# A change to a kernel

A Trainium2 kernel in Tile. Each change is traced through the code before it is run; then its result is given, and at the end why.

## The inputs

From the reference program:

~~~python
D_MODEL = 1024
BATCH = 1
SEQ = 512
DEPTH = 2
GRID_W = 64
CTX_LEN = 256
HEAD_DIM = 64
N_Q_HEADS = 8
N_KV_HEADS = 2
Q_PER_KV = N_Q_HEADS // N_KV_HEADS
ATTN_WIDTH = N_Q_HEADS * HEAD_DIM
KV_WIDTH = N_KV_HEADS * HEAD_DIM
WINDOW = 128
BLOCK = 128
ROPE_BASE = 10000.0
POOL_WINDOWS = (2, 4, 8, 16)
POOL_GROUP = 64
POOL_WIDTH = POOL_GROUP * len(POOL_WINDOWS)
CONV_WIDTH = 256
CONV_K = 31
N_BRANCH = 3
SPLIT_POOL = POOL_WIDTH
SPLIT_Q = SPLIT_POOL + ATTN_WIDTH
SPLIT_K = SPLIT_Q + KV_WIDTH
SPLIT_V = SPLIT_K + KV_WIDTH
SPLIT_CONV = SPLIT_V + 2 * CONV_WIDTH
IN_WIDTH = SPLIT_CONV + N_BRANCH * D_MODEL
D_FF = 4 * D_MODEL
ALPHA = (2 * DEPTH) ** 0.25
BETA = (8 * DEPTH) ** -0.25
LN_EPS = 1e-5
NEG = -1e30
kernel_name = "hybrid_pool_swa_conformer_deepnorm_dit"
_drawn_inputs = setup_inputs
def setup_inputs(seed: int = 0) -> dict:
    key = jax.random.key(seed)
    ks = jax.random.split(key, 32)
    f = jnp.float32
    D = D_MODEL
    def nrm(k, shape, s):
        return jax.random.normal(k, shape, f) * s
    return {
        "x": nrm(ks[0], (BATCH, SEQ, D), 1.0),
        "c": nrm(ks[1], (BATCH, D), 1.0),
        "ctx": nrm(ks[2], (BATCH, CTX_LEN, D), 1.0),
        "c_ctx": nrm(ks[3], (D,), 1.0),
        "w_mod": nrm(ks[4], (DEPTH, D, 6 * D), 0.5 * D ** -0.5),
        "b_mod": nrm(ks[5], (DEPTH, 6 * D), 0.02),
        "w_in": nrm(ks[6], (DEPTH, D, IN_WIDTH), D ** -0.5),
        "b_in": nrm(ks[7], (DEPTH, IN_WIDTH), 0.02),
        "pool_w": nrm(ks[8], (DEPTH, len(POOL_WINDOWS), POOL_GROUP, POOL_GROUP), POOL_GROUP ** -0.5),
        "pool_scale": 1.0 + nrm(ks[9], (DEPTH, POOL_WIDTH), 0.02),
        "w_pool_out": nrm(ks[10], (DEPTH, POOL_WIDTH, D), POOL_WIDTH ** -0.5),
        "attn_sink": nrm(ks[11], (DEPTH, N_Q_HEADS), 0.5),
        "w_attn_out": nrm(ks[12], (DEPTH, ATTN_WIDTH, D), ATTN_WIDTH ** -0.5),
        "conv_w": nrm(ks[13], (DEPTH, CONV_K, CONV_WIDTH), CONV_K ** -0.5),
        "conv_b": nrm(ks[14], (DEPTH, CONV_WIDTH), 0.02),
        "conv_ln_g": 1.0 + nrm(ks[15], (DEPTH, CONV_WIDTH), 0.02),
        "conv_ln_b": nrm(ks[16], (DEPTH, CONV_WIDTH), 0.02),
        "w_conv_out": nrm(ks[17], (DEPTH, CONV_WIDTH, D), CONV_WIDTH ** -0.5),
        "w_out": nrm(ks[18], (DEPTH, D, D), BETA * D ** -0.5),
        "ln1_g": 1.0 + nrm(ks[19], (DEPTH, D), 0.02),
        "ln1_b": nrm(ks[20], (DEPTH, D), 0.02),
        "w_mlp1": nrm(ks[21], (DEPTH, D, D_FF), D ** -0.5),
        "b_mlp1": nrm(ks[22], (DEPTH, D_FF), 0.02),
        "w_mlp2": nrm(ks[23], (DEPTH, D_FF, D), BETA * D_FF ** -0.5),
        "b_mlp2": nrm(ks[24], (DEPTH, D), 0.02),
        "ln2_g": 1.0 + nrm(ks[25], (DEPTH, D), 0.02),
        "ln2_b": nrm(ks[26], (DEPTH, D), 0.02),
    }
def setup_inputs(seed=0):
    import zlib
    import numpy as np
    out = dict(_drawn_inputs(seed))
    spreads = {}
    factors = {'ctx': 8.0,
     'c_ctx': 4.197,
     'b_mod': 3.352,
     'b_in': 8.0,
     'pool_scale': 8.0,
     'attn_sink': 8.0,
     'w_attn_out': 2.76,
     'conv_b': 8.0,
     'conv_ln_g': 8.0,
     'conv_ln_b': 8.0,
     'b_mlp1': 8.0,
     'b_mlp2': 8.0}
    for name, (base, spread) in spreads.items():
        noise = np.random.default_rng([zlib.crc32(name.encode()), seed]).standard_normal(out[name].shape)
        drawn = base * np.exp(spread * noise) if base else spread * noise
        out[name] = __import__('jax').numpy.asarray(drawn.astype(out[name].dtype))
    for name, factor in factors.items():
        out[name] = (out[name] * factor).astype(out[name].dtype)
    return out
~~~

## The kernel

This version passes the check below. Parts that the changes do not touch are left out, as marked.

~~~python
import math
from contextlib import ExitStack
import numpy as np
import concourse.bass as bass
import concourse.tile as tile
from concourse import mybir
from concourse._compat import with_exitstack
F32 = mybir.dt.float32
F32R = mybir.dt.float32r
AF = mybir.ActivationFunctionType
ALU = mybir.AluOpType
AX = mybir.AxisListType
PSUM = bass.MemoryType.PSUM
DRAM = bass.MemoryType.DRAM
P = 128
D = 1024
KD = D // P
TL, TC = 512, 256
TA = TL + TC
DEPTH = 2
NH, NKV, HD = 8, 2, 64
SCALE = HD ** -0.5
ALPHA = (2 * DEPTH) ** 0.25
EPS = 1e-5
NEG = -1e30
CK = 31
HALO = CK // 2
PADP = 8
RW = TL + 2 * HALO
RB = 6
NIN = 36
NF = 32
GRP = 4
NGRP = NF // GRP
NRING = 6
NEXTRA = 4
T_POOL, T_Q, T_K, T_V, T_A, T_B, T_G = 0, 2, 6, 7, 8, 10, 12
POOL_W = (2, 4, 8, 16)
SHUF = [(i + 16) % 32 for i in range(32)]
@with_exitstack
def backbone(ctx: ExitStack, tc: tile.TileContext, I: dict, out: bass.AP):
    nc = tc.nc
    V, S, G, T = nc.vector, nc.scalar, nc.gpsimd, nc.tensor
    cst = ctx.enter_context(tc.tile_pool(name="cst", bufs=1))
    ab = ctx.enter_context(tc.tile_pool(name="ab", bufs=1))
    dram = ctx.enter_context(tc.tile_pool(name="dram", bufs=1, space=DRAM))
    psa = ctx.enter_context(tc.tile_pool(name="psa", bufs=4, space=PSUM))
    cnt = {"n": 0}
    def uid(s):
        cnt["n"] += 1
        return f"{s}_{cnt['n']}"
    def bank(pool=None):
        return (pool or psa).tile([P, 512], F32, tag="ps", name=uid("ps"))
    def load(pool, ap, tag, **kw):
        t = pool.tile(list(ap.shape), F32, tag=tag, name=uid(tag), **kw)
        nc.sync.dma_start(out=t, in_=ap)
        return t
    ident = load(cst, I["ident"], "ident")
    idr = cst.tile([P, P], F32R, tag="idr", name="idr")
    V.tensor_copy(idr, ident)
    mhalf = cst.tile([P, 8], F32, tag="mhalf", name="mhalf")
    V.memset(mhalf, -0.5)
    sc = cst.tile([P, KD, 32], F32, tag="sc", name="sc")
    AB = [
        [ab.tile([P, KD, TA], F32R, tag=f"{n}{h}", name=f"act{n}{h}") for h in "hl"]
        for n in "ab"
    ]
    wp = ctx.enter_context(tc.tile_pool(name="wp", bufs=NRING))
    ring = {"n": 0, "lo": 0, "extra": None}
    def raw():
        return wp.tile([P, 512], F32, tag="raw", name=uid("raw"), bufs=6)
    def weight_unit(ap):
        r = raw()
        nc.sync.dma_start(out=r, in_=ap)
        n = NRING + (NEXTRA if ring["extra"] else 0)
        pool = wp if ring["n"] % n < NRING else ring["extra"]
        ring["n"] += 1
        wh = pool.tile([P, 512], F32R, tag="wh", name=uid("wh"))
        wl = pool.tile([P, 512], F32R, tag="wl", name=uid("wl"))
        S.copy(wh, r)
        ring["lo"] += 1
        e = V if ring["lo"] % 3 == 0 else G
        e.tensor_tensor(out=wl, in0=r, in1=wh[:].bitcast(F32), op=ALU.subtract)
        return wh, wl
    def weight_a(ap):
        u = [weight_unit(ap[:, c:c + 512]) for c in range(0, ap.shape[1], 512)]
        def at(hl, k):
            return u[k // 4][hl][:, (k % 4) * P:(k % 4 + 1) * P]
        return at
    def mm_a(w, x, ks, outs, w0=0):
        for n, k in enumerate(ks):
            first, last = n == 0, n == len(ks) - 1
            for hl, xs in ((0, (0, 1)), (1, (0,))):
                for xi in xs:
                    for ps, sl in outs:
                        T.matmul(ps, w(hl, w0 + n), x[xi][:, k, sl],
                                 start=(first and hl == 0 and xi == 0),
                                 stop=(last and hl == 1))
    def mm_b(ps, x, k0, n, tsl, w):
        for k in range(n):
            wh, wl = w[k]
            T.matmul(ps, x[0][:, k0 + k, tsl], wh, start=(k == 0), stop=False)
            T.matmul(ps, x[0][:, k0 + k, tsl], wl, start=False, stop=False)
            T.matmul(ps, x[1][:, k0 + k, tsl], wh, start=False, stop=(k == n - 1))
    modT = {}
    grow = {}
    def mod_steps(i, s, pool):
        ps = bank(pool)
# ... lines 109 to 121 left out
        if s in (2, 5):
            d = dram.tile([2, D], F32, tag=f"g{i}{s}", name=uid("gd"))
# ... lines 124 to 126 left out
        else:
            for h in range(2):
                T.transpose(ps[:, 256 + h * P:256 + (h + 1) * P], row[:, h * P:(h + 1) * P], ident)
            m = cst.tile([P, 2, 4, 2], F32, tag=f"mT{i % 2}{s}", name=uid("mT"))
# ... lines 131 to 137 left out
    def mod_section(i, s, pool=None):
        for _ in mod_steps(i, s, pool):
            pass
    LS, CS = slice(0, TL), slice(TL, TA)
    def split(hi, lo, src, eh, el):
        if eh is S:
            S.copy(hi, src)
        else:
            eh.tensor_copy(hi, src)
        el.tensor_tensor(out=lo, in0=src, in1=hi.bitcast(F32), op=ALU.subtract)
    def stats(pool, n):
        return pool.tile([P, n, 6], F32, tag="st", name=uid("st"), bufs=6)
    def ln_finish(pool, st):
        mv = pool.tile([P, 2], F32, tag="mv", name=uid("mv"), bufs=6)
        V.bn_aggr(mv, st)
        rs = pool.tile([P, 3], F32, tag="rs", name=uid("rs"), bufs=6)
        V.tensor_scalar(out=rs[:, 0:1], in0=mv[:, 1:2], scalar1=EPS, scalar2=None, op0=ALU.add)
        G.tensor_tensor(out=rs[:, 1:2], in0=rs[:, 0:1], in1=mhalf[:, 0:1], op=ALU.pow)
        V.scalar_tensor_tensor(out=rs[:, 2:3], in0=mv[:, 0:1], scalar=-1.0, in1=rs[:, 1:2],
                               op0=ALU.mult, op1=ALU.mult)
        return mv[:, 0:1], rs[:, 1:2], rs[:, 2:3]
    def normalise(pool, xt, nt):
        st = stats(pool, 2)
        for h in range(2):
            V.bn_stats(st[:, h, :], xt[:, h * 512:(h + 1) * 512])
        mu, rs, nmr = ln_finish(pool, st)
        V.tensor_scalar(out=nt[:, 0:512], in0=xt[:, 0:512], scalar1=mu, scalar2=rs,
                        op0=ALU.subtract, op1=ALU.mult)
        S.activation(nt[:, 512:1024], xt[:, 512:1024], AF.Identity, bias=nmr, scale=rs)
    def modulate(pool, nt, i, s, st, dst, tt):
        sh, scl = modT[i, s][:, st, :], modT[i, s + 1][:, st, :]
        for h in range(2):
            ps = bank()
            for k in range(4):
                kk = 4 * h + k
                T.transpose(ps[:, k * P:(k + 1) * P], nt[:, kk * P:(kk + 1) * P], ident)
            hf = pool.tile([P, 4, P], F32, tag="hf", name=uid("hf"), bufs=2)
            for k in range(4):
                kk = 4 * h + k
                src = ps[:, k * P:(k + 1) * P]
                if k % 2 == 0:
                    V.tensor_scalar(out=hf[:, k, :], in0=src, scalar1=scl[:, kk:kk + 1],
                                    scalar2=sh[:, kk:kk + 1], op0=ALU.mult, op1=ALU.add)
                else:
                    S.activation(hf[:, k, :], src, AF.Identity, bias=sh[:, kk:kk + 1],
                                 scale=scl[:, kk:kk + 1])
            sl = (slice(None), slice(4 * h, 4 * h + 4), slice(tt * P, (tt + 1) * P))
            split(dst[0][sl], dst[1][sl], hf[:, :, :], S, G)
    def conv_branch(pool, i, j, cvec, ps_a, ps_b, b_in, st, dst):
        n = TL if st == 0 else TC
        sg = pool.tile([P, RW], F32, tag="t", name=uid("sgb"), bufs=RB)
        S.activation(sg[:, :n], ps_b, AF.Sigmoid, bias=b_in[:, T_B + j:T_B + j + 1])
        gl = pool.tile([P, RW], F32, tag="t", name=uid("gl"), bufs=RB)[:, :n + 2 * HALO]
        G.memset(gl[:, 0:HALO], 0.0)
        G.memset(gl[:, HALO + n:], 0.0)
        V.scalar_tensor_tensor(out=gl[:, HALO:HALO + n], in0=ps_a,
                               scalar=b_in[:, T_A + j:T_A + j + 1], in1=sg[:, :n],
                               op0=ALU.add, op1=ALU.mult)
        acc = pool.tile([P, n], F32, tag=f"ca{st}", name=uid("ca"), bufs=2)
        V.tensor_scalar(out=acc, in0=gl[:, 0:n], scalar1=cvec[:, j, 0:1], scalar2=cvec[:, j, 31:32],
                        op0=ALU.mult, op1=ALU.add)
        for k in range(1, CK):
            V.scalar_tensor_tensor(out=acc, in0=gl[:, k:k + n], scalar=cvec[:, j, k:k + 1],
                                   in1=acc, op0=ALU.mult, op1=ALU.add)
        return acc
    def conv_norm(pool, cvec, accs, st, dst):
        n = TL if st == 0 else TC
        base = 0 if st == 0 else TL
        for b0 in range(0, n, 256):
            pts = [bank() for _ in range(2)]
            for q in range(2):
                c0 = b0 + q * P
                pt = bank()
                for j in range(2):
                    T.transpose(pt[:, j * P:(j + 1) * P], accs[j][:, c0:c0 + P], ident)
                sb = stats(pool, 1)
                V.bn_stats(sb[:, 0, :], pt[:, 0:256])
                mu, rs, _ = ln_finish(pool, sb)
                nt = pool.tile([P, RW], F32, tag="t", name=uid("cn"), bufs=RB)[:, :256]
                V.tensor_scalar(out=nt, in0=pt[:, 0:256], scalar1=mu, scalar2=rs,
                                op0=ALU.subtract, op1=ALU.mult)
                for j in range(2):
                    T.transpose(pts[j][:, q * P:(q + 1) * P], nt[:, j * P:(j + 1) * P], ident)
            for j in range(2):
                g, b = cvec[:, j, 32:33], cvec[:, j, 33:34]
                y = pool.tile([P, RW], F32, tag="t", name=uid("cy"), bufs=RB)[:, :256]
                V.tensor_scalar(out=y, in0=pts[j][:, 0:256], scalar1=g, scalar2=b,
                                op0=ALU.mult, op1=ALU.add)
                sg = pool.tile([P, RW], F32, tag="t", name=uid("cs"), bufs=RB)[:, :256]
                S.activation(sg, y, AF.Sigmoid)
                V.tensor_mul(y, y, sg)
                sl = (slice(None), 2 + j, slice(base + b0, base + b0 + 256))
                split(dst[0][sl], dst[1][sl], y[:, :], S, G)
    def pool_branch(pool, j, ps, b_in, inv, st, dst):
        n = TL if st == 0 else TC
        base = 0 if st == 0 else TL
        w = n + 2 * PADP
        up = pool.tile([P, RW], F32, tag="t", name=uid("up"), bufs=RB)[:, :w]
        G.memset(up[:, 0:PADP], 0.0)
        G.memset(up[:, PADP + n:], 0.0)
        S.activation(up[:, PADP:PADP + n], ps, AF.Identity, bias=b_in[:, T_POOL + j:T_POOL + j + 1])
        prev, lvl = up, 0
        s = {}
        for lvl in range(1, 2 * j + 3):
            o = 1 << (lvl - 1)
            t = pool.tile([P, RW], F32, tag="t", name=uid("pw"), bufs=RB)[:, :w]
            r0 = 64 if lvl == 2 * j + 2 else 0
            lo = o // 2
            hi_ = o - lo if o == 1 else lo
            if o == 1:
                a, b = prev[r0:, 0:w - 1], prev[r0:, 1:w]
                G.tensor_tensor(out=t[r0:, 1:w], in0=a, in1=b, op=ALU.add)
                valid = (1, w)
            else:
                v0, v1 = valid
                a, b = prev[r0:, v0:v1 - 2 * lo], prev[r0:, v0 + 2 * lo:v1]
                G.tensor_tensor(out=t[r0:, v0 + lo:v1 - lo], in0=a, in1=b, op=ALU.add)
                valid = (v0 + lo, v1 - lo)
            s[lvl] = t
            prev = t
        d = pool.tile([P, RW], F32, tag="t", name=uid("pd"), bufs=RB)[:, :n]
        for h in range(2):
            lvl = 2 * j + 1 + h
            r = slice(64 * h, 64 * h + 64)
            t = s[lvl]
            V.scalar_tensor_tensor(out=d[r, :], in0=t[r, PADP:PADP + n], scalar=1.0 / (1 << lvl),
                                   in1=up[r, PADP:PADP + n], op0=ALU.mult, op1=ALU.subtract)
            for e, c in ((0, 0), (1, n - 8)):
                V.tensor_mul(d[r, c:c + 8], t[r, PADP + c:PADP + c + 8], inv[r, j, e * 8:e * 8 + 8])
                V.tensor_sub(d[r, c:c + 8], d[r, c:c + 8], up[r, PADP + c:PADP + c + 8])
        sl = (slice(None), 4 + j, slice(base, base + n))
        split(dst[0][sl], dst[1][sl], d[:, :], S, G)
    def rope(pool, qf, cs):
        sh = pool.tile([P, TL], F32, tag="rs1", name=uid("rsh"), bufs=1)
        V.stream_shuffle(out=sh, in_=qf[:, LS], mask=SHUF)
        G.tensor_tensor(out=sh, in0=sh, in1=cs[:, 1, :], op=ALU.mult)
        V.tensor_mul(qf[:, LS], qf[:, LS], cs[:, 0, :])
        V.tensor_add(qf[:, LS], qf[:, LS], sh)
    def softmax_pv(pool, pp, g, heads, Pt, nk, vtiles, negm, sums, V_, sink, dst, qsl):
        es = pp.tile([P, 4], F32, tag="es", name=uid("es"), bufs=2)
# ... lines 278 to 284 left out
        for n, vt in enumerate(vtiles):
# ... lines 286 to 288 left out
            ph = pp.tile([P, 512], F32R, tag="pth", name=uid("pth"), bufs=2)
            pl = pp.tile([P, 512], F32R, tag="ptl", name=uid("ptl"), bufs=2)
# ... lines 291 to 295 left out
        t1 = pp.tile([64, 4, P], F32, tag="t1", name=uid("t1"), bufs=1)
        S.copy(t1, po[64:128, :].rearrange("p (a q) -> p a q", a=4))
        ot = pp.tile([P, 2, P], F32, tag="ot", name=uid("ot"), bufs=2)
# ... lines 299 to 301 left out
        sl = (slice(None), slice(4 + 2 * g, 6 + 2 * g), qsl)
        split(dst[0][sl], dst[1][sl], ot[:, :, :], S, V)
    def attn_ctx(pool, pp, pss, g, nb, Q, KH, KL, V_, nsink, sink, dst):
        qsl = slice(TL + nb * P, TL + (nb + 1) * P)
        s = pss.tile([P, 1024], F32, tag="S", name=uid("S"))
        for a in range(4):
            o = s[:, a * 256:(a + 1) * 256]
            T.matmul(o, Q[a][:, qsl], KH[g][:, CS], start=True, stop=False)
            T.matmul(o, Q[a][:, qsl], KL[g][:, CS], start=False, stop=True)
        negm = pp.tile([P, 4], F32, tag="ngm", name=uid("ngm"), bufs=2)
        mx = pp.tile([P, 4], F32, tag="mx", name=uid("mx"), bufs=2)
        V.tensor_reduce(out=mx, in_=s.rearrange("p (a k) -> p a k", a=4), axis=AX.X, op=ALU.max)
        V.scalar_tensor_tensor(out=negm, in0=mx, scalar=-SCALE, in1=nsink[:, 4 * g:4 * g + 4],
                               op0=ALU.mult, op1=ALU.min)
        sums = pp.tile([P, 4], F32, tag="sums", name=uid("sums"), bufs=2)
        Pt = []
        for a in range(4):
            p = pp.tile([P, 640], F32, tag="P", name=uid("P"), bufs=4)
            S.activation(p[:, :256], s[:, a * 256:(a + 1) * 256], AF.Exp, bias=negm[:, a:a + 1],
                         scale=SCALE, accum_out=sums[:, a:a + 1])
            Pt.append(p[:, :256])
        softmax_pv(pool, pp, g, None, Pt, 256, [4, 5], negm, sums, V_, sink, dst, qsl)
    def attn_lat(pool, pp, pss, g, n, Q, KH, KL, V_, nsink, sink, dst, masks):
# ... lines 325 to 329 left out
        negm = pp.tile([P, 4], F32, tag="ngm", name=uid("ngm"), bufs=2)
        mx = pp.tile([P, 4], F32, tag="mx", name=uid("mx"), bufs=2)
        sums = pp.tile([P, 4], F32, tag="sums", name=uid("sums"), bufs=2)
        Pt = []
        for a in range(4):
            s = pss.tile([P, 1024], F32, tag="S", name=uid("S"))
# ... lines 336 to 348 left out
            V.scalar_tensor_tensor(out=negm[:, a:a + 1], in0=mx[:, a:a + 1], scalar=-SCALE,
                                   in1=nsink[:, 4 * g + a:4 * g + a + 1], op0=ALU.mult, op1=ALU.min)
            p = pp.tile([P, 640], F32, tag="P", name=uid("P"), bufs=4)
            S.activation(p[:, :nk], o, AF.Exp, bias=negm[:, a:a + 1], scale=SCALE,
                         accum_out=sums[:, a:a + 1])
            Pt.append(p[:, :nk])
        softmax_pv(pool, pp, g, None, Pt, nk, list(range(t0, t1 + 1)) + [4, 5], negm, sums, V_, sink,
                   dst, qsl)
    def w_phase(i, A, B, has_ctx, fill):
        outs_all = [(0, LS), (1, CS)] if has_ctx else [(0, LS)]
        W = TA if has_ctx else TL
        with ExitStack() as ph:
            sm = ph.enter_context(tc.tile_pool(name=f"smW{i}", bufs=1, reuse_waits="tile"))
            b_in = load(sm, I["b_in"][i], "b_in")
            cvec = load(sm, I["cvec"][i], "cvec")
            inv = load(sm, I["inv"], "inv")
            psc = load(sm, I["psc"][i], "psc")
            sink = load(sm, I["sink"][i], "sink")
            nsink = sm.tile([P, NH], F32, tag="nsink", name=uid("nsink"))
            V.tensor_scalar(out=nsink, in0=sink, scalar1=-1.0, scalar2=None, op0=ALU.mult)
            bg = sm.tile([P, 3 * KD], F32, tag="bg", name=uid("bg"))
            V.tensor_scalar(out=bg, in0=b_in[:, T_G:], scalar1=0.5, scalar2=None, op0=ALU.mult)
            mg = ph.enter_context(tc.tile_pool(name=f"mg{i}", bufs=3, reuse_waits="tile"))
            sgd = [dram.tile([P, W], F32, tag=f"sg{i}{m}", name=uid("sgd")) for m in range(KD)]
            mfd = [dram.tile([P, W], F32, tag=f"mf{i}{m}", name=uid("mfd")) for m in range(KD)]
            def proj(t, both):
                w = weight_a(I["win"][i, t])
                o = [(bank()[:, :TL], LS)]
                if both:
                    o.append((bank()[:, :TC], CS))
                mm_a(w, A, range(KD), o)
                return [x[0] for x in o]
            def gate(m, b):
                t = KD * b + m
                g = mg.tile([P, W], F32, tag="sg", name=uid("sg"))
                for ps, sl in zip(proj(T_G + t, has_ctx), (LS, CS)):
                    S.activation(g[:, sl], ps, AF.Tanh, bias=bg[:, t:t + 1], scale=0.5)
                return g
            def branch(w, ks, w0, g):
                o = [(bank()[:, :sl.stop - sl.start], sl) for _, sl in outs_all]
                mm_a(w, B, ks, o, w0)
                for ps, sl in o:
                    V.scalar_tensor_tensor(out=g[:, sl], in0=g[:, sl], scalar=1.0, in1=ps,
                                           op0=ALU.add, op1=ALU.mult)
            with ExitStack() as mix:
                kv = mix.enter_context(tc.tile_pool(name=f"kv{i}", bufs=1, reuse_waits="tile"))
                pss = mix.enter_context(tc.tile_pool(name=f"pss{i}", bufs=2, space=PSUM, reuse_waits="tile"))
                cs = load(kv, I["cs"], "cs")
                masks = kv.tile([P, 2, P], F32R, tag="masks", name=uid("masks"))
                KH = [kv.tile([P, TA], F32R, tag=f"kh{g}", name=uid("kh")) for g in range(NKV)]
                KL = [kv.tile([P, TA], F32R, tag=f"kl{g}", name=uid("kl")) for g in range(NKV)]
                V_ = kv.tile([P, 6, NKV, P], F32R, tag="V", name=uid("V"))
                def evac(ps, t):
                    qf = kv.tile([P, TA], F32, tag="qf", name=uid("qf"))
                    for st, p_ in enumerate(ps):
                        sl = (LS, CS)[st]
                        S.activation(qf[:, sl], p_, AF.Identity, bias=b_in[:, t:t + 1])
                    return qf
                def queries(g):
                    Q = [kv.tile([P, W], F32R, tag=f"q{a}", name=uid("q")) for a in range(4)]
                    for jj in range(2):
                        t = T_Q + 2 * g + jj
                        qf = evac(proj(t, has_ctx), t)
                        rope(kv, qf, cs)
                        for par in range(2):
                            r = slice(64 * par, 64 * par + 64)
                            ro = slice(64 - 64 * par, 128 - 64 * par)
                            q = Q[2 * jj + par]
                            V.tensor_copy(q[r, :W], qf[r, :W])
                            V.tensor_tensor(out=q[ro, :W], in0=qf[r, :W], in1=q[r, :W].bitcast(F32),
                                            op=ALU.subtract)
                    return Q
                with ExitStack() as t12:
                    cp = t12.enter_context(tc.tile_pool(name=f"cp{i}", bufs=1, reuse_waits="tile"))
                    mraw = load(cp, I["masks"], "mraw")
                    V.tensor_copy(masks, mraw)
                    accs = {0: [], 1: []}
                    for j in range(2):
                        pa = proj(T_A + j, has_ctx)
                        pb = proj(T_B + j, has_ctx)
                        for st in range(len(pa)):
                            accs[st].append(conv_branch(cp, i, j, cvec, pa[st], pb[st], b_in, st, B))
                    for j in range(2):
                        pu = proj(T_POOL + j, has_ctx)
                        for st in range(len(pu)):
                            pool_branch(cp, j, pu[st], b_in, inv, st, B)
                    for j in range(2):
                        pw = load(cp, I["poolw"][i, j], "pw")
                        pwh = cp.tile([P, P], F32R, tag="pwh", name=uid("pwh"))
                        pwl = cp.tile([P, P], F32R, tag="pwl", name=uid("pwl"))
                        split(pwh[:, :], pwl[:, :], pw[:, :], S, V)
                        for st, sl in outs_all:
                            n = TL if st == 0 else TC
                            ps = bank()[:, :n]
                            x = (B[0][:, 4 + j, sl], B[1][:, 4 + j, sl])
                            T.matmul(ps, pwh, x[0], start=True, stop=False)
                            T.matmul(ps, pwh, x[1], start=False, stop=False)
                            T.matmul(ps, pwl, x[0], start=False, stop=True)
                            y = cp.tile([P, RW], F32, tag="t", name=uid("py"), bufs=RB)
                            S.activation(y[:, :n], ps, AF.Identity, scale=psc[:, j:j + 1])
                            split(B[0][:, j, sl], B[1][:, j, sl], y[:, :n], V, G)
                    kf = evac(proj(T_K, True), T_K)
                    rope(kv, kf, cs)
                    for g in range(NKV):
# ... lines 453 to 455 left out
                        for r2 in (0, 64):
                            V.tensor_tensor(out=KL[g][r2:r2 + 64, :], in0=kf[r, :],
                                            in1=KH[g][r, :].bitcast(F32), op=ALU.subtract)
                    vf = evac(proj(T_V, True), T_V)
                    for t0 in (0, 4):
                        nt = 4 if t0 == 0 else 2
                        pt = bank()
                        for t in range(nt):
                            T.transpose(pt[:, t * P:(t + 1) * P], vf[:, (t0 + t) * P:(t0 + t + 1) * P], ident)
# ... lines 465 to 467 left out
                            S.copy(vh, src[:, :, g, :])
                            V.tensor_tensor(out=vl, in0=src[:, :, g, :], in1=vh.bitcast(F32), op=ALU.subtract)
                    Q = queries(0)
                    for st, _ in outs_all:
                        conv_norm(cp, cvec, accs[st], st, B)
                pp = mix.enter_context(tc.tile_pool(name=f"pp{i}", bufs=1, reuse_waits="tile"))
                def attend(g, Q):
                    for n in range(4):
                        attn_lat(kv, pp, pss, g, n, Q, KH, KL, V_, nsink, sink, B, masks)
                    if has_ctx:
                        for nb in range(2):
                            attn_ctx(kv, pp, pss, g, nb, Q, KH, KL, V_, nsink, sink, B)
                attend(0, Q)
                for m in range(KD):
                    nc.sync.dma_start(out=sgd[m], in_=gate(m, 1))
                attend(1, queries(1))
                for m in range(KD):
                    w = weight_a(I["wbr"][i, m][:, 0:4 * P])
                    d = []
                    for n, b in enumerate((0, 2)):
                        g = gate(m, b)
                        branch(w, (2 * n, 2 * n + 1), 2 * n, g)
                        d.append(g)
                    G.tensor_tensor(out=d[0], in0=d[0], in1=d[1], op=ALU.add)
                    nc.sync.dma_start(out=mfd[m], in_=d[0])
                fill()
            fin = ph.enter_context(tc.tile_pool(name=f"fin{i}", bufs=3, reuse_waits="tile"))
            for m in range(KD):
                w = weight_a(I["wbr"][i, m][:, 4 * P:8 * P])
                g = fin.tile([P, W], F32, tag="g", name=uid("fg"))
                nc.sync.dma_start(out=g, in_=sgd[m])
                d = fin.tile([P, W], F32, tag="d", name=uid("fd"))
                nc.sync.dma_start(out=d, in_=mfd[m])
                branch(w, (4, 5, 6, 7), 0, g)
                V.tensor_add(d, d, g)
                split(A[0][:, m, :W], A[1][:, m, :W], d[:, :], S, G)
    xres = {}
    def m_phase(i, A, B, has_ctx, last, todo):
        NT = 6 if has_ctx else 4
        with ExitStack() as ph:
            wx = ph.enter_context(tc.tile_pool(name=f"wx{i}", bufs=NEXTRA, reuse_waits="tile"))
            sm = ph.enter_context(tc.tile_pool(name=f"smM{i}", bufs=1, reuse_waits="tile"))
            psb = ph.enter_context(tc.tile_pool(name=f"psbM{i}", bufs=3, space=PSUM, reuse_waits="tile"))
            psm = ph.enter_context(tc.tile_pool(name=f"psmM{i}", bufs=1, space=PSUM, reuse_waits="tile"))
            ring["extra"] = wx
            b1 = load(sm, I["b1"][i], "b1")
            def fillers():
                for a in todo:
                    yield from mod_steps(*a, psm)
            filler = fillers()
            def fill(n):
                for _ in range(n):
                    next(filler, None)
            def bcast(ap, name):
                t = sm.tile([P, D], F32, tag="bc", name=uid(name), bufs=4)
                nc.sync.dma_start(out=t, in_=ap.partition_broadcast(P))
                return t
            def rows(tag):
                return [sm.tile([P, D], F32, tag="R", name=uid(tag), bufs=NT) for _ in range(NT)]
            def half(src, h):
                t = sm.tile([P, 512], F32, tag="xh", name=uid("xh"), bufs=2)
                nc.sync.dma_start(out=t, in_=src[:, h * 512:(h + 1) * 512])
                return t
            def post(y, st, lng, lnb):
                mu, rs, nmr = ln_finish(sm, st)
                for h in range(2):
                    sl = slice(h * 512, h * 512 + 512)
                    S.activation(y[:, sl], y[:, sl], AF.Identity, bias=nmr, scale=rs)
                    V.tensor_mul(y[:, sl], y[:, sl], lng[:, sl])
                    G.tensor_tensor(out=y[:, sl], in0=y[:, sl], in1=lnb[:, sl], op=ALU.add)
            def norm_mod(y, li, s, tt):
                nt = sm.tile([P, D], F32, tag="nt", name=uid("nt"), bufs=1)
                normalise(sm, y, nt)
                modulate(sm, nt, li, s, tt // 4, B, tt)
            gb = [bcast(grow[i, 2][st], "g1") for st in range(2 if has_ctx else 1)]
            lng, lnb = bcast(I["ln1_g"][i], "lng"), bcast(I["ln1_b"][i], "lnb")
            R = rows("R")
            sts = [stats(sm, 2) for _ in range(NT)]
            x1d = [dram.tile([P, D], F32, tag=f"x1_{i}_{tt}", name=uid("x1d")) for tt in range(NT)]
            for h in range(2):
                ws = [weight_unit(I["wout"][i, h, k]) for k in range(KD)]
                hs = slice(h * 512, (h + 1) * 512)
                for tt in range(NT):
                    xh = half(xres[tt], h)
                    ps = bank(psb)
                    mm_b(ps, A, 0, KD, slice(tt * P, (tt + 1) * P), ws)
                    V.scalar_tensor_tensor(out=R[tt][:, hs], in0=ps, scalar=0.5, in1=gb[tt // 4][:, hs],
                                           op0=ALU.mult, op1=ALU.mult)
                    V.scalar_tensor_tensor(out=R[tt][:, hs], in0=xh, scalar=ALPHA, in1=R[tt][:, hs],
                                           op0=ALU.mult, op1=ALU.add)
                    V.bn_stats(sts[tt][:, h, :], R[tt][:, hs])
                    if h == 1:
                        post(R[tt], sts[tt], lng, lnb)
                        nc.sync.dma_start(out=x1d[tt], in_=R[tt])
                        norm_mod(R[tt], i, 3, tt)
            gb = [bcast(grow[i, 5][st], "g2") for st in range(2 if has_ctx else 1)] if (i, 5) in grow else None
            acc = rows("acc")
            for t in acc:
                nc.sync.dma_start(out=t, in_=I["b2"][i].partition_broadcast(P))
            halves = [slice(0, 256), slice(256, 512)] + ([CS] if has_ctx else [])
            streams = [LS] + ([CS] if has_ctx else [])
            def hidden(ps, sl, ft, k):
                n = sl.stop - sl.start
                r = sm.tile([P, TL], F32, tag="hr", name=uid("hr"), bufs=2)[:, :n]
                S.activation(r, ps, AF.Relu, bias=b1[:, ft:ft + 1])
                S.activation(r, r, AF.Square)
                split(A[0][:, k, sl], A[1][:, k, sl], r, V, V)
            for gI in range(NGRP):
                base = (gI % 2) * GRP
                if gI == 0:
                    w = [weight_a(I["w1"][i, f]) for f in range(GRP)]
                    for sl in halves:
                        for f in range(GRP):
                            ps = bank()[:, :256]
                            mm_a(w[f], B, range(KD), [(ps, sl)])
                            hidden(ps, sl, f, base + f)
                else:
                    for f in range(GRP):
                        ft = gI * GRP + f
                        w = weight_a(I["w1"][i, ft])
                        o = [(bank()[:, :sl.stop - sl.start], sl) for sl in streams]
                        mm_a(w, B, range(KD), o)
                        for ps, sl in o:
                            hidden(ps, sl, ft, base + f)
                        fill(2)
                if gI == NGRP - 3:
                    gb = [bcast(grow[i, 5][st], "g2") for st in range(2 if has_ctx else 1)]
                    lng, lnb = bcast(I["ln2_g"][i], "lng"), bcast(I["ln2_b"][i], "lnb")
                    sts = [stats(sm, 2) for _ in range(NT)]
                lastg = gI == NGRP - 1
                ws = {}
                order = [(h, tt) for h in range(2) for tt in range(NT)]
                if lastg:
                    order = [(h, tt) for tt in range(NT) for h in range(2)]
                for h, tt in order:
                    if h not in ws:
                        ws[h] = [weight_unit(I["w2"][i, gI, h, k]) for k in range(GRP)]
                    ps = bank(psb)
                    mm_b(ps, A, base, GRP, slice(tt * P, (tt + 1) * P), ws[h])
                    hs = slice(h * 512, (h + 1) * 512)
# ... lines 608 to 615 left out
                    t = sm.tile([P, TL], F32, tag="hr", name=uid("hr"), bufs=2)
# ... lines 617 to 625 left out
                    if tt < 4:
                        xres[tt] = dram.tile([P, D], F32, tag=f"x2_{i}_{tt}", name=uid("x2d"))
# ... lines 628 to 630 left out
    A, B = AB
    for tt in range(6):
        xres[tt] = I["x"][tt * P:(tt + 1) * P, :] if tt < 4 else I["ctx"][(tt - 4) * P:(tt - 3) * P, :]
    with tc.tile_pool(name="init", bufs=1, reuse_waits="tile") as ip:
# ... lines 635 to 637 left out
        nT = ip.tile([P, KD, TA], F32, tag="nT", name="nT")
        for tt in range(6):
            xt = ip.tile([P, D], F32, tag="xt", name=uid("xt"), bufs=6)
# ... lines 641 to 663 left out
    def fill_w(i):
        def f():
            if i == 0:
                for s in (2, 3, 4):
                    mod_section(0, s)
        return f
    for i in range(DEPTH):
# ... lines 671 to 674 left out
        A, B = B, A
def _pack(inp):
# ... lines 677 to 687 left out
    def cols(w, n):
        return w.reshape(DEPTH, KD, P, n, P).transpose(0, 3, 2, 1, 4).reshape(DEPTH, n, P, KD * P)
    o["win"] = cols(a["w_in"], NIN)
    o["b_in"] = a["b_in"].reshape(DEPTH, NIN, P).transpose(0, 2, 1)
    pw = np.zeros((DEPTH, 2, 2, 64, 2, 64), f)
# ... lines 693 to 698 left out
    o["wbr"] = cols(br, KD)
    o["sink"] = np.repeat(a["attn_sink"][:, None, :], P, axis=1)
    cv = np.zeros((DEPTH, P, 2, 34), f)
    cv[..., 0:CK] = a["conv_w"].reshape(DEPTH, CK, 2, P).transpose(0, 3, 2, 1)
    for n, k in enumerate(("conv_b", "conv_ln_g", "conv_ln_b")):
        cv[..., CK + n] = a[k].reshape(DEPTH, 2, P).transpose(0, 2, 1)
    o["cvec"] = cv
    o["wout"] = a["w_out"].reshape(DEPTH, KD, P, 2, 512).transpose(0, 3, 1, 2, 4)
    o["w1"] = cols(a["w_mlp1"], NF)
    o["b1"] = a["b_mlp1"].reshape(DEPTH, NF, P).transpose(0, 2, 1)
    o["w2"] = a["w_mlp2"].reshape(DEPTH, NGRP, GRP, P, 2, 512).transpose(0, 1, 4, 2, 3, 5)
    o["b2"] = a["b_mlp2"]
    for k in ("ln1_g", "ln1_b", "ln2_g", "ln2_b"):
        o[k] = a[k]
    o["ident"] = np.eye(P, dtype=f)
    t = np.arange(TL)
    inv = (f(10000.0) ** (-np.arange(16, dtype=f) / f(16))).astype(f)
    p = np.arange(P) % HD
    e = p % 32
    pos = np.where((p // 32 == 0)[:, None], (t // 64)[None], (t % 64)[None]).astype(f)
    ang = pos * inv[e % 16][:, None]
    sign = np.where(e < 16, f(-1), f(1))[:, None]
    o["cs"] = np.stack([np.cos(ang), np.sin(ang) * sign], axis=1).astype(f)
    q, k = np.arange(P)[:, None], np.arange(P)[None]
    o["masks"] = np.stack([np.where(k >= q, 0, NEG), np.where(k <= q, 0, NEG)], axis=1).astype(f)
    iv = np.zeros((P, 2, 16), f)
    for g, w in enumerate(POOL_W):
        tt = np.arange(8)
        left = tt + w // 2 - np.maximum(tt - w // 2, 0)
        n = 64
        tr = n - 8 + tt
        right = np.minimum(tr + w // 2, n) - (tr - w // 2)
        iv[64 * (g % 2):64 * (g % 2) + 64, g // 2] = np.concatenate([1.0 / left, 1.0 / right])
    o["inv"] = iv
    return {k: np.ascontiguousarray(v, dtype=v.dtype) for k, v in o.items()}
def kernel(**inputs):
    import concourse.bacc as bacc
    from concourse.bass_utils import run_bass_kernel_spmd
    arrays = {f"in_{k}": v for k, v in _pack(inputs).items()}
    nc = bacc.Bacc("TRN2", target_bir_lowering=False, num_devices=1)
    I = {
        k[3:]: nc.dram_tensor(k, v.shape, mybir.dt.from_np(v.dtype), kind="ExternalInput").ap()
        for k, v in arrays.items()
    }
    out = nc.dram_tensor("out_0", (TL, D), F32, kind="ExternalOutput").ap()
# ... lines 744 to 748 left out
~~~

## The check

Each version is built for the chip and then run in the instruction-level simulator with its race detector on. The run must end, and the outputs must be finite and agree with the reference within bounds. A version can fail by a data race, a semaphore race, a deadlock, NaN or inf, wrong values, a read of memory that it has not written, or a refusal by the build. The simulator fills memory that was never written with NaN and refuses most reads of bytes that still belong to an earlier tile. Tile gives a tile its slot at its first write; tiles of one tag take their slots in the order in which the code first writes them, while other ready work may be reordered; a deadlock over slots is found when the kernel is built. The race detector takes semaphore waits and drains, with what follows from them, as order. Queue order serves between TensorE's matmuls and transposes, except in the row-tile case below; on another engine it does not order a compute instruction's write after an earlier compute instruction's read, whatever the distance. It also counts as data races, when nothing orders them, two engines on one PSUM bank and 32-partition quadrant, reads included; two matmuls from different row tiles of one tiling mode into one bank and quadrant; and two Pool instructions in which different Q7 cores both read or both write the same 16 partitions, the cores being counted from each operand's start partition. A wait on an engine's compute instruction covers its earlier compute instructions. Most reads of SBUF or PSUM bytes last written under another tensor's name are refused, padding included.

## Change 1, to the kernel above

~~~diff
--- before.py
+++ after.py
@@ -27,7 +27,7 @@
 HALO = CK // 2
 PADP = 8
 RW = TL + 2 * HALO
-RB = 6
+RB = 5
 NIN = 36
 NF = 32
 GRP = 4
@@ -44,7 +44,7 @@
     cst = ctx.enter_context(tc.tile_pool(name="cst", bufs=1))
     ab = ctx.enter_context(tc.tile_pool(name="ab", bufs=1))
     dram = ctx.enter_context(tc.tile_pool(name="dram", bufs=1, space=DRAM))
-    psa = ctx.enter_context(tc.tile_pool(name="psa", bufs=4, space=PSUM))
+    psa = ctx.enter_context(tc.tile_pool(name="psa", bufs=2, space=PSUM))
     cnt = {"n": 0}
     def uid(s):
         cnt["n"] += 1
@@ -68,7 +68,7 @@
     wp = ctx.enter_context(tc.tile_pool(name="wp", bufs=NRING))
     ring = {"n": 0, "lo": 0, "extra": None}
     def raw():
-        return wp.tile([P, 512], F32, tag="raw", name=uid("raw"), bufs=6)
+        return wp.tile([P, 512], F32, tag="raw", name=uid("raw"), bufs=5)
     def weight_unit(ap):
         r = raw()
         nc.sync.dma_start(out=r, in_=ap)
@@ -183,16 +183,19 @@
                                  scale=scl[:, kk:kk + 1])
             sl = (slice(None), slice(4 * h, 4 * h + 4), slice(tt * P, (tt + 1) * P))
             split(dst[0][sl], dst[1][sl], hf[:, :, :], S, G)
-    def conv_branch(pool, i, j, cvec, ps_a, ps_b, b_in, st, dst):
+    def glu(pool, j, ps_a, ps_b, b_in, st):
         n = TL if st == 0 else TC
         sg = pool.tile([P, RW], F32, tag="t", name=uid("sgb"), bufs=RB)
         S.activation(sg[:, :n], ps_b, AF.Sigmoid, bias=b_in[:, T_B + j:T_B + j + 1])
-        gl = pool.tile([P, RW], F32, tag="t", name=uid("gl"), bufs=RB)[:, :n + 2 * HALO]
+        gl = pool.tile([P, n + 2 * HALO], F32, tag=f"gl{st}", name=uid("gl"), bufs=2)
         G.memset(gl[:, 0:HALO], 0.0)
         G.memset(gl[:, HALO + n:], 0.0)
-        V.scalar_tensor_tensor(out=gl[:, HALO:HALO + n], in0=ps_a,
-                               scalar=b_in[:, T_A + j:T_A + j + 1], in1=sg[:, :n],
-                               op0=ALU.add, op1=ALU.mult)
+        mid = gl[:, HALO:HALO + n]
+        S.activation(mid, ps_a, AF.Identity, bias=b_in[:, T_A + j:T_A + j + 1])
+        G.tensor_tensor(out=mid, in0=mid, in1=sg[:, :n], op=ALU.mult)
+        return gl
+    def conv(pool, j, cvec, gl, st):
+        n = TL if st == 0 else TC
         acc = pool.tile([P, n], F32, tag=f"ca{st}", name=uid("ca"), bufs=2)
         V.tensor_scalar(out=acc, in0=gl[:, 0:n], scalar1=cvec[:, j, 0:1], scalar2=cvec[:, j, 31:32],
                         op0=ALU.mult, op1=ALU.add)
@@ -204,7 +207,8 @@
         n = TL if st == 0 else TC
         base = 0 if st == 0 else TL
         for b0 in range(0, n, 256):
-            pts = [bank() for _ in range(2)]
+            pb = bank()
+            pts = [pb[:, 0:256], pb[:, 256:512]]
             for q in range(2):
                 c0 = b0 + q * P
                 pt = bank()
@@ -371,11 +375,12 @@
             mg = ph.enter_context(tc.tile_pool(name=f"mg{i}", bufs=3, reuse_waits="tile"))
             sgd = [dram.tile([P, W], F32, tag=f"sg{i}{m}", name=uid("sgd")) for m in range(KD)]
             mfd = [dram.tile([P, W], F32, tag=f"mf{i}{m}", name=uid("mfd")) for m in range(KD)]
+            psg = ph.enter_context(tc.tile_pool(name=f"psg{i}", bufs=2, space=PSUM, reuse_waits="tile"))
             def proj(t, both):
                 w = weight_a(I["win"][i, t])
-                o = [(bank()[:, :TL], LS)]
+                o = [(bank(psg)[:, :TL], LS)]
                 if both:
-                    o.append((bank()[:, :TC], CS))
+                    o.append((bank(psg)[:, :TC], CS))
                 mm_a(w, A, range(KD), o)
                 return [x[0] for x in o]
             def gate(m, b):
@@ -385,7 +390,7 @@
                     S.activation(g[:, sl], ps, AF.Tanh, bias=bg[:, t:t + 1], scale=0.5)
                 return g
             def branch(w, ks, w0, g):
-                o = [(bank()[:, :sl.stop - sl.start], sl) for _, sl in outs_all]
+                o = [(bank(psg)[:, :sl.stop - sl.start], sl) for _, sl in outs_all]
                 mm_a(w, B, ks, o, w0)
                 for ps, sl in o:
                     V.scalar_tensor_tensor(out=g[:, sl], in0=g[:, sl], scalar=1.0, in1=ps,
@@ -420,33 +425,15 @@
                     return Q
                 with ExitStack() as t12:
                     cp = t12.enter_context(tc.tile_pool(name=f"cp{i}", bufs=1, reuse_waits="tile"))
-                    mraw = load(cp, I["masks"], "mraw")
-                    V.tensor_copy(masks, mraw)
-                    accs = {0: [], 1: []}
+                    mraw = cp.tile([P, RW], F32, tag="t", name=uid("mraw"), bufs=RB)[:, :2 * P]
+                    nc.sync.dma_start(out=mraw, in_=I["masks"])
+                    V.tensor_copy(masks, mraw.rearrange("p (m k) -> p m k", m=2))
+                    gls = {}
                     for j in range(2):
                         pa = proj(T_A + j, has_ctx)
                         pb = proj(T_B + j, has_ctx)
                         for st in range(len(pa)):
-                            accs[st].append(conv_branch(cp, i, j, cvec, pa[st], pb[st], b_in, st, B))
-                    for j in range(2):
-                        pu = proj(T_POOL + j, has_ctx)
-                        for st in range(len(pu)):
-                            pool_branch(cp, j, pu[st], b_in, inv, st, B)
-                    for j in range(2):
-                        pw = load(cp, I["poolw"][i, j], "pw")
-                        pwh = cp.tile([P, P], F32R, tag="pwh", name=uid("pwh"))
-                        pwl = cp.tile([P, P], F32R, tag="pwl", name=uid("pwl"))
-                        split(pwh[:, :], pwl[:, :], pw[:, :], S, V)
-                        for st, sl in outs_all:
-                            n = TL if st == 0 else TC
-                            ps = bank()[:, :n]
-                            x = (B[0][:, 4 + j, sl], B[1][:, 4 + j, sl])
-                            T.matmul(ps, pwh, x[0], start=True, stop=False)
-                            T.matmul(ps, pwh, x[1], start=False, stop=False)
-                            T.matmul(ps, pwl, x[0], start=False, stop=True)
-                            y = cp.tile([P, RW], F32, tag="t", name=uid("py"), bufs=RB)
-                            S.activation(y[:, :n], ps, AF.Identity, scale=psc[:, j:j + 1])
-                            split(B[0][:, j, sl], B[1][:, j, sl], y[:, :n], V, G)
+                            gls[j, st] = glu(cp, j, pa[st], pb[st], b_in, st)
                     kf = evac(proj(T_K, True), T_K)
                     rope(kv, kf, cs)
                     for g in range(NKV):
@@ -468,6 +455,29 @@
                             S.copy(vh, src[:, :, g, :])
                             V.tensor_tensor(out=vl, in0=src[:, :, g, :], in1=vh.bitcast(F32), op=ALU.subtract)
                     Q = queries(0)
+                    for j in range(2):
+                        pu = proj(T_POOL + j, has_ctx)
+                        for st in range(len(pu)):
+                            pool_branch(cp, j, pu[st], b_in, inv, st, B)
+                    for j in range(2):
+                        pw = cp.tile([P, RW], F32, tag="t", name=uid("pw"), bufs=RB)[:, :P]
+                        nc.sync.dma_start(out=pw, in_=I["poolw"][i, j])
+                        pwh = cp.tile([P, P], F32R, tag="pwh", name=uid("pwh"))
+                        pwl = cp.tile([P, P], F32R, tag="pwl", name=uid("pwl"))
+                        split(pwh[:, :], pwl[:, :], pw, S, V)
+                        for st, sl in outs_all:
+                            n = TL if st == 0 else TC
+                            ps = bank()[:, :n]
+                            x = (B[0][:, 4 + j, sl], B[1][:, 4 + j, sl])
+                            T.matmul(ps, pwh, x[0], start=True, stop=False)
+                            T.matmul(ps, pwh, x[1], start=False, stop=False)
+                            T.matmul(ps, pwl, x[0], start=False, stop=True)
+                            y = cp.tile([P, RW], F32, tag="t", name=uid("py"), bufs=RB)
+                            S.activation(y[:, :n], ps, AF.Identity, scale=psc[:, j:j + 1])
+                            split(B[0][:, j, sl], B[1][:, j, sl], y[:, :n], V, G)
+                    for m in range(KD):
+                        nc.sync.dma_start(out=sgd[m], in_=gate(m, 1))
+                    accs = {st: [conv(cp, j, cvec, gls[j, st], st) for j in range(2)] for st, _ in outs_all}
                     for st, _ in outs_all:
                         conv_norm(cp, cvec, accs[st], st, B)
                 pp = mix.enter_context(tc.tile_pool(name=f"pp{i}", bufs=1, reuse_waits="tile"))
@@ -478,9 +488,8 @@
                         for nb in range(2):
                             attn_ctx(kv, pp, pss, g, nb, Q, KH, KL, V_, nsink, sink, B)
                 attend(0, Q)
-                for m in range(KD):
-                    nc.sync.dma_start(out=sgd[m], in_=gate(m, 1))
-                attend(1, queries(1))
+                Q = queries(1)
+                attend(1, Q)
                 for m in range(KD):
                     w = weight_a(I["wbr"][i, m][:, 0:4 * P])
                     d = []
@@ -507,7 +516,7 @@
         with ExitStack() as ph:
             wx = ph.enter_context(tc.tile_pool(name=f"wx{i}", bufs=NEXTRA, reuse_waits="tile"))
             sm = ph.enter_context(tc.tile_pool(name=f"smM{i}", bufs=1, reuse_waits="tile"))
-            psb = ph.enter_context(tc.tile_pool(name=f"psbM{i}", bufs=3, space=PSUM, reuse_waits="tile"))
+            psb = ph.enter_context(tc.tile_pool(name=f"psbM{i}", bufs=5, space=PSUM, reuse_waits="tile"))
             psm = ph.enter_context(tc.tile_pool(name=f"psmM{i}", bufs=1, space=PSUM, reuse_waits="tile"))
             ring["extra"] = wx
             b1 = load(sm, I["b1"][i], "b1")
@@ -544,10 +553,14 @@
             R = rows("R")
             sts = [stats(sm, 2) for _ in range(NT)]
             x1d = [dram.tile([P, D], F32, tag=f"x1_{i}_{tt}", name=uid("x1d")) for tt in range(NT)]
-            for h in range(2):
+            passes = [(0, range(4)), (1, range(4))]
+            if has_ctx:
+                passes = [(0, range(4)), (1, range(NT)), (0, range(4, NT))]
+            seen = set()
+            for h, tts in passes:
                 ws = [weight_unit(I["wout"][i, h, k]) for k in range(KD)]
                 hs = slice(h * 512, (h + 1) * 512)
-                for tt in range(NT):
+                for tt in tts:
                     xh = half(xres[tt], h)
                     ps = bank(psb)
                     mm_b(ps, A, 0, KD, slice(tt * P, (tt + 1) * P), ws)
@@ -556,10 +569,11 @@
                     V.scalar_tensor_tensor(out=R[tt][:, hs], in0=xh, scalar=ALPHA, in1=R[tt][:, hs],
                                            op0=ALU.mult, op1=ALU.add)
                     V.bn_stats(sts[tt][:, h, :], R[tt][:, hs])
-                    if h == 1:
+                    if tt in seen:
                         post(R[tt], sts[tt], lng, lnb)
                         nc.sync.dma_start(out=x1d[tt], in_=R[tt])
                         norm_mod(R[tt], i, 3, tt)
+                    seen.add(tt)
             gb = [bcast(grow[i, 5][st], "g2") for st in range(2 if has_ctx else 1)] if (i, 5) in grow else None
             acc = rows("acc")
             for t in acc:
@@ -578,14 +592,14 @@
                     w = [weight_a(I["w1"][i, f]) for f in range(GRP)]
                     for sl in halves:
                         for f in range(GRP):
-                            ps = bank()[:, :256]
+                            ps = bank(psb)[:, :256]
                             mm_a(w[f], B, range(KD), [(ps, sl)])
                             hidden(ps, sl, f, base + f)
                 else:
                     for f in range(GRP):
                         ft = gI * GRP + f
                         w = weight_a(I["w1"][i, ft])
-                        o = [(bank()[:, :sl.stop - sl.start], sl) for sl in streams]
+                        o = [(bank(psb)[:, :sl.stop - sl.start], sl) for sl in streams]
                         mm_a(w, B, range(KD), o)
                         for ps, sl in o:
                             hidden(ps, sl, ft, base + f)
@@ -720,7 +734,7 @@
     sign = np.where(e < 16, f(-1), f(1))[:, None]
     o["cs"] = np.stack([np.cos(ang), np.sin(ang) * sign], axis=1).astype(f)
     q, k = np.arange(P)[:, None], np.arange(P)[None]
-    o["masks"] = np.stack([np.where(k >= q, 0, NEG), np.where(k <= q, 0, NEG)], axis=1).astype(f)
+    o["masks"] = np.concatenate([np.where(k >= q, 0, NEG), np.where(k <= q, 0, NEG)], axis=1).astype(f)
     iv = np.zeros((P, 2, 16), f)
     for g, w in enumerate(POOL_W):
         tt = np.arange(8)
~~~

### Trace

1. The diff, hunk by hunk.
- `RB` 6 to 5: tag "t" in `cp` has five slots.
- `psa` 4 to 2 banks: every plain `bank()` call.
- `raw` 6 to 5 slots in `wp`.
- `conv_branch` splits into `glu` and `conv`; new tags `gl0`, `gl1` with `bufs=2`; ScalarE now reads `ps_a`, GpSimd multiplies in SBUF.
- `conv_norm`: `pts` become two halves of one bank `pb`.
- New PSUM pool `psg`, `bufs=2`, tag "ps"; `proj` and `branch` take their banks from it.
- `mraw` and `pw` move to tag "t"; the pool branch moves after `queries(0)`; the gates for `sgd` move into `t12`; `conv` runs after them.
- `queries(1)` is bound to `Q` before `attend(1, Q)`.
- `psb` 3 to 5 banks; the `wout` loop runs in `passes` with a `seen` set; the MLP hidden matmuls use `bank(psb)`.
- `masks` is packed as [128, 256] by `concatenate`.

2. Does PSUM have room? In `w_phase`: `psa` 2, `psg` 2, `pss` 2 × [128, 1024] fp32 = 2 × 2 banks = 4. The total is 8. In `m_phase`: `psa` 2, `psb` 5, `psm` 1, again 8. The Trainium skill, "PSUM — Partial Sum Buffer", gives eight banks of 2 KiB per partition, so both phases fit exactly.

3. Does `has_ctx` take the value True? The layer loop, `mod_steps`, `softmax_pv` and parts of `attn_lat` and `m_phase` are left out. The printed code builds `outs_all`, `attn_ctx` and `NT = 6` for the context stream, so one layer is traced with `has_ctx` True; the other value follows in step 7.

4. The GLU loop on `psg`, trip `j = 0`, `has_ctx` True.
`pa = proj(T_A + j, has_ctx)` makes two tiles of tag "ps" in `psg`: pa0 for `LS` and pa1 for `CS`. In `mm_a` the innermost loop is `for ps, sl in outs`, so the first matmul writes pa0 and the second writes pa1. They take slots 0 and 1.
`pb = proj(T_B + j, has_ctx)` makes pb0 and pb1 in the same pool and tag. These are the third and fourth tiles, and both slots are held. pb0 needs pa0 or pa1 released; pb1 needs the other.
A tile is released after its last reader. The only reader of pa0 is `S.activation(mid, ps_a, AF.Identity, ...)` in `glu` for `st = 0`; the only reader of pa1 is the same line for `st = 1`.

5. Does that reader wait on `pb`? In the old code it did directly: `scalar_tensor_tensor` read `ps_a` and `sg` together, and four banks held pa0, pa1, pb0, pb1 at once. In the new code the operands of the `ps_a` activation are `ps_a`, `b_in` and `mid`, a slice of `gl`. It does not read `sg`. The Sigmoid on `ps_b` stands before it in the code on ScalarE, but it writes tag "t", a different tag, and ready work may be reordered. So code order alone does not make a cycle.

6. Can `gl` get its slot? `gl` has tag `gl0` or `gl1` with `bufs=2`, and each tag has exactly two tiles, `j = 0` and `j = 1`. Its first write is `G.memset(gl[:, 0:HALO], 0.0)`, which depends on nothing from PSUM. The activation into `mid` then needs only the finished pa0 group. It runs ahead of the blocked Sigmoid, pa0 is released, and pa1 likewise through `gl1`. pb0 and pb1 take the two slots, the Sigmoids read them into `sg` tiles, and they are released. Trip `j = 1` repeats this with the second `gl` slots. The weights: `pa` holds two units and `pb` two, out of `NRING = 6`. The `sg` tiles follow `mraw` in tag "t" order and each is freed by the GpSimd multiply. The suspected cycle closes on the new `gl` tags, provided the scheduler issues the `ps_a` activation early.

7. With `has_ctx` False, `pa` and `pb` are one tile each and fit two slots. `proj(T_K, True)` takes two slots, and `evac` reads both.

8. Tag "t" with five slots in `pool_branch`. For `j = 0`: `up`, levels 1 and 2, `d` make four. For `j = 1`: `range(1, 5)` gives `up`, t1 to t4, `d`, six tiles. t1 is last read by the level 2 add, and t2 by the level 3 add; the `d` lines read `s[3]`, `s[4]` and `up`. When `d` is written, `up`, t3, t4 are live, and t1's slot is free. The peak is four.

9. `conv_norm` on two `psa` banks. For `q = 0`, `pt` is written first, then `pb` at the second set of transposes. For `q = 1`, the new `pt` takes the slot freed after `V.tensor_scalar(out=nt, in0=pt...)`. The four transposes into `pb` cover columns 0, 256, 128 and 384, each 128 wide, and nothing accumulates. Only VectorE reads `pb`, after all four writes. In tag "t", `y` and `sg` pairs stay below five.

10. Other `bank()` users with `psa` at two. `modulate` holds one bank per `h`. The V transposes hold one per `t0`. `softmax_pv` holds `po` across a loop whose bank calls are left out; `po` plus one transient bank would fit, and the lines do not show more. `mod_steps` takes one `ps`.

11. SBUF in `cp`. Removed, before padding: one "t" slot 2168 bytes, `mraw` 1024, `pw` 512, one `raw` 2048, a total of 5752. Added, before padding: `gl0` 2 × 542 × 4 = 4336, `gl1` 2 × 286 × 4 = 2288, a total of 6624. `mg` is entered before `cp` in both versions. Growth is about 0.9 KiB; the full total cannot be formed.

12. New operands. `G.tensor_tensor(out=mid, in0=mid, in1=sg[:, :n])` is SBUF only, all from partition 0, so each Q7 core keeps its own partitions; the memsets write disjoint columns. `mraw` is [128, 256], matching the concatenated masks, and `p (m k) -> p m k` restores the stack. The arithmetic stays (a + bias) × sigmoid.

13. Moved reads. `gate(m, 1)` reads only `A`, and `sgd[m]` is written before `fin` loads it. `B` rows 4 and 5 are written by `pool_branch`, read by the `pw` matmuls, then overwritten by attention, in the old order. `conv` reads `gl` fully written by both memsets and `mid`.

14. The `passes` loop. Without context: h 0 adds tiles 0 to 3 to `seen`, h 1 posts them. With context: pass 2 posts 0 to 3 and writes h 1 of tiles 4 and 5; pass 3 writes h 0 of those and posts. Both halves of `sts[tt]` and `R[tt]` exist before `post`. Each pass holds eight weight units in a ring of ten. The pool is chosen by `ring["n"] % 10`, so eight consecutive units need at most six from `wp` and four from `wx`. The third pass shifts the counter by eight, and later eight-unit groups obey the same bound.

15. Weighing. No printed line forces a race, an unwritten read or wrong values. The riskiest new access is the `ps_a` read with `psg` at two banks: four tiles are created before any reader. It closes on `S.activation(mid, ps_a, ...)` no longer needing `sg`, and on `gl` owning its own tags. The next risks are a hidden third live `psa` bank in `softmax_pv` and the small SBUF growth. The forecast is a pass, with a build deadlock as the likeliest alternative.

Verdict before the run: it passes the check (chance of passing: 62 in 100).

### Result

The version passed the check.

## Why change 1 passed

A near version deadlocked:

~~~text
DeadlockException: Deadlock detected!
Tile S_374_2158 (needed by I-2159, InstMatmult from kernel.py::341) is waiting for a slot of tag 'S' of pool 'pss0' (bufs=2); all of that tag's slots are held by S_370_2138, S_372_2148.
Tile ps_326_2010 (needed by I-2011, InstMatmult from kernel.py::215) is waiting for a slot of tag 'ps' of pool 'psa' (bufs=2); all of that tag's slots are held by ps_319_1993, ps_320_1994.
Tile q_517_2703 (needed by I-2777, InstTensorCopy from kernel.py::421) is waiting for a slot of tag 'q0' of pool 'kv0' (bufs=1); all of that tag's slots are held by q_169_925.
[cut]
~~~

From that version to this one:

~~~diff
--- before.py
+++ after.py
@@ -208,5 +208,6 @@
         base = 0 if st == 0 else TL
         for b0 in range(0, n, 256):
-            pts = [bank() for _ in range(2)]
+            pb = bank()
+            pts = [pb[:, 0:256], pb[:, 256:512]]
             for q in range(2):
                 c0 = b0 + q * P
~~~

The rule comes from the code and the message: tiles of one tag that must be live together cannot outnumber the tag's slots, and `psa` now has `bufs=2`.

The tightest place is `conv_norm`. The near version kept `pts = [bank() for _ in range(2)]`. Both tiles are first written by the transposes of `q = 0` and are read only in the `for j` loop after `q = 1`. The `pt = bank()` of `q = 1` is then a third live tile, and the readers of `pts` depend on it through `nt`. The message has this shape: `ps_326_2010` waits for tag 'ps' of 'psa' (bufs=2), held by `ps_319_1993` and `ps_320_1994`. Line 215 of the near version is the transpose into `pt`, and the `uid` count fits: the two `pts` are 319 and 320, `q = 0` takes 321 to 325 (`pt`, `st`, `mv`, `rs`, `cn`), and the `pt` of `q = 1` is 326. The waits on 'S' and 'q0' likely follow from the same stall. That deadlock was found at build, so no program resulted.

In the passing kernel `psa` had four banks, enough for these three tiles.

This version uses `pb = bank()` with `pts = [pb[:, 0:256], pb[:, 256:512]]`, so only `pb` and one `pt` are live. The four transposes write disjoint 128-column ranges, nothing accumulates, and only VectorE reads `pb`. A run on a chip: not run.

The trace in hindsight. Step 9 decided it: `pb` plus one `pt` fits two `psa` banks. Step 15 ranked `psg` as riskiest instead; steps 4 to 6 closed that soundly.

Step 8 holds. In `pool_branch` for `j = 1`, three "t" tiles must be live at once until `d` is written; then it is four: `up`, `s[3]`, `s[4]`, `d`.

Step 11 is false in counting the `raw` slot under `cp`: that tag belongs to `wp`. The growth of about 0.9 KiB is for both pools together; `cp` alone grows by 6624 − 3704 = 2920 bytes before padding.

Steps 3 and 10 rested on left-out lines (`has_ctx`, `softmax_pv`, `mod_steps`), step 6 on scheduler reordering, and step 11 on an unformed total. The pass shows that none of these broke the build or the simulator run.

To carry over. When a change lowers a PSUM pool's `bufs`, count for every user of that tag the tiles that are written and not yet past their last access when the next tile needs its first write, above all tiles made outside a loop that allocates another inside it. Two non-accumulating 256-column fp32 outputs can share one bank to bring the count down.
